# A change to a kernel

A Trainium2 kernel in raw Bass. Each change is traced through the code before it is run; then its result is given, and at the end why.

## The inputs

From the reference program:

~~~python
D_MODEL = 1024
BATCH = 1
SEQ = 512
DEPTH = 2
N_MIXERS = 2
MIX_WIDTH = D_MODEL
X_WIDTH = D_MODEL // 4
N_X_HEADS = 4
X_HEAD_DIM = X_WIDTH // N_X_HEADS
SEQ_MIX_WIDTH = MIX_WIDTH - X_WIDTH
LIN_HEAD_DIM = 128
N_LIN_HEADS = SEQ_MIX_WIDTH // LIN_HEAD_DIM
CONV_WIDTH = 4
CHUNK = 64
SB_HEAD_DIM = 64
N_SB_HEADS = SEQ_MIX_WIDTH // SB_HEAD_DIM
SB_BLOCK = 128
N_MEM = 256
D_FF = 4 * D_MODEL
EPS = 1e-6
N_A_LAYERS = (DEPTH + 1) // 2
N_B_LAYERS = DEPTH // 2
IN_A = 4 * SEQ_MIX_WIDTH + 2 * N_LIN_HEADS + X_WIDTH
IN_B = 3 * SEQ_MIX_WIDTH + X_WIDTH
DEPTH_2 = 1
HG_HEADS = 8
HG_DK = 128
HG_DV = D_MODEL // HG_HEADS
HG_KW = HG_HEADS * HG_DK
HG_VW = HG_HEADS * HG_DV
HG_CHUNK = 32
CONV_WIDTH_2 = D_MODEL
CONV_K = 31
IN_SIZES = (HG_KW, HG_KW, HG_VW, HG_VW, CONV_WIDTH_2, CONV_WIDTH_2, D_MODEL, D_MODEL)
IN_SPLITS = tuple(int(s) for s in np.cumsum(IN_SIZES)[:-1])
N_IN = sum(IN_SIZES)
PEER_HEADS = 8
PEER_NKEYS = 128
PEER_EXPERTS = PEER_NKEYS * PEER_NKEYS
def setup_inputs(seed=0):
    out = dict(first_inputs(seed))
    for name, value in second_inputs(seed + 1).items():
        if name != "x":
            out[name + "_2"] = value
    return out
def setup_inputs(seed=0):
    import zlib
    import numpy as np
    out = dict(_drawn_inputs(seed))
    spreads = {}
    factors = {'mem_norm': 3.521,
     'dt_bias_a': 8.0,
     'ada_b_2': 7.698,
     'norm1_g_2': 8.0,
     'lb_logits_2': 3.765,
     'hg_norm_g_2': 8.0,
     'conv_b_2': 64.0,
     'conv_ln_g_2': 64.0,
     'conv_ln_b_2': 64.0,
     'norm2_g_2': 40.023,
     'final_g_2': 7.812}
    for name, (base, spread) in spreads.items():
        noise = np.random.default_rng([zlib.crc32(name.encode()), seed]).standard_normal(out[name].shape)
        drawn = base * np.exp(spread * noise) if base else spread * noise
        out[name] = jnp.asarray(drawn.astype(out[name].dtype))
    for name, factor in factors.items():
        out[name] = (out[name] * factor).astype(out[name].dtype)
    return out
~~~

## The kernel

This version passes the check below. Parts that the changes do not touch are left out, as marked.

~~~python
from contextlib import ExitStack
import concourse.bass as bass
from concourse import mybir
F32 = mybir.dt.float32
F32R = mybir.dt.float32r
U32 = mybir.dt.uint32
ALU = mybir.AluOpType
ACT = mybir.ActivationFunctionType
AX_X = mybir.AxisListType.X
P = 128
SEQ = 512
D = 1024
DT = D // P
TT = SEQ // P
DEPTH = 2
XW = D // 4
# ... lines 17 to 29 left out
LEVELS = 7
HH = 8
CONV_B = 31
PH = 8
NKEY = 128
TOPK = 16
HP = 2 * PH
RING = 4
UNIT_K = 8
UNIT_N = 256
# ... lines 40 to 46 stand in the diff
class Unit:
    def __init__(self, u, src, cols, slot, load, before):
        self.u, self.src, self.cols = u, src, cols
        self.slot, self.load, self.before = slot, load, before
        self.then = None
def build(nc, a, out):
    ctx = ExitStack()
    with ctx:
        def sb(name, shape, dt=F32):
            return ctx.enter_context(nc.sbuf_tensor(name, shape, dt))
        def sem(name):
            return ctx.enter_context(nc.semaphore(name))
        ring = sb("weight_ring", [P, RING, UNIT_K * UNIT_N])
        X = sb("residual", [P, DT, SEQ])
        with nc.sbuf_tensor("split_normed", [P, DT, SEQ], F32R) as split_H:
            pass
        H = sb("normed", [P, DT, SEQ])
# ... lines 64 to 66 left out
        ARENA = 24960
        with nc.sbuf_tensor("split_arena", [P, ARENA], F32R) as split_arena:
            pass
        arena = sb("arena", [P, ARENA])
        ident = sb("ident", [P, P])
# ... lines 72 to 77 left out
        zeros = sb("zeros", [P, P])
        level_mask = sb("level_mask", [P, LEVELS, P])
# ... lines 80 to 92 left out
        memv = sb("mem_values", [P, DEPTH, 2, XW])
# ... lines 94 to 96 left out
        psum = [ctx.enter_context(nc.psum_tensor(f"bank{i}", [P, 512], F32)) for i in range(8)]
        voff = {}
        at = 0
        for name, n in VROWS:
            voff[name] = at
            at += n
        VN = at
        def vcol(name, i):
            return vec[:, voff[name] + i:voff[name] + i + 1]
        def region(off, tiles, width=SEQ):
# ... lines 107 to 112 stand in the diff
        s_mem = sem("mem_landed")
        s_vec = sem("vectors_landed")
        s_const = sem("constants_built")
# ... lines 116 to 118 left out
        count = {"aux": 0, "unit": 0}
        uses = [0] * 8
        units = []
        def aux(bank):
            count["aux"] += 1
            uses[bank] += 1
            return Tile(psum_full, count["aux"], bank, uses[bank])
        slot_units = [[] for _ in range(RING)]
        def unit(src, cols=UNIT_N, slots=RING):
            held = slot_units[len(units) % slots]
            u = Unit(len(units), src, cols, len(units) % slots, len(held) + 1, held[-1] if held else None)
            held.append(u)
            units.append(u)
            return u
# ... lines 133 to 138 stand in the diff
        ada_units, ada_tiles = [], []
        def follow(u):
# ... lines 141 to 146 left out
        def close_ada():
            first = ada_tiles[-1].end if ada_tiles else 0
# ... lines 149 to 151 left out
        def column_units(w, first, n, ada=False):
# ... lines 153 to 209 left out
        GH = 3
# ... lines 211 to 304 left out
        zga_units, zga_tiles = column_units(w2, Z_GA, D // UNIT_N)
        hg_sums = [aux(4 + h % 4) for h in range(HH)]
        ya_units, ya_tiles = column_units(a["w_a_2"][0], 0, D // UNIT_N)
        wo_units, wo_tiles = column_units(a["w_out_2"][0], 0, D // UNIT_N)
        split_units(ya_units + wo_units)
        norms.append(aux(4))
        key_turn = [aux(4 + i) for i in range(HP // 4)]
        SG = 2
        pq_units, pq_tiles, tok_turns, peer_scores = [], [], [], [[]]
        wq = k_major(a["peer_wq_2"][0])
# ... lines 315 to 321 stand in the diff
        peer_scores.append([aux(4 + i) for i in range(HP // 4)])
# ... lines 323 to 332 stand in the diff
        k_f = region(LH * SEQ, LH)
        v_f = region(2 * LH * SEQ, LH)
# ... lines 335 to 339 left out
        beta6 = arena[0:LH, A_SMALL:A_SMALL + SEQ]
        gc6 = arena[0:LH, A_SMALL + SEQ:A_SMALL + 2 * SEQ]
# ... lines 342 to 393 left out
        wide_lo = split_region(A2 + DT * SEQ, DT)
        wide_w = [split_arena[:, F2 + i * 2048:F2 + (i + 1) * 2048].rearrange("p (s n) -> p s n", n=1024) for i in range(2)]
# ... lines 396 to 411 stand in the diff
        part_u, part_f = rs[:, 0:NE].bitcast(U32), rs[:, NE:2 * NE]
# ... lines 413 to 427 stand in the diff
        rstd_ready = sem("rstd_ready")
        norm_out = sem("normed_ready")
# ... lines 430 to 479 left out
        gate2_ready = sem("output_gate_ready")
        s_keys = sem("keys_landed")
# ... lines 482 to 499 stand in the diff
            eng.wait_ge(t.sem, t.n)
        def have(eng, t):
            eng.wait_ge(bank_out[t.bank], t.use)
        def free(pe, t):
            if t.use > 1:
                pe.wait_ge(bank_out[t.bank], t.use - 1)
# ... lines 506 to 513 left out
            def link(self, ins):
                self.eng.wait_ge(self.s, self.mark(ins))
            def wait(self, n):
                self.eng.wait_ge(self.s, n)
        def bc_mid(ap, n):
            return ap.unsqueeze(1).to_broadcast([ap.shape[0], n, ap.shape[1]])
        def bc_last(ap, n):
            return ap.unsqueeze(2).to_broadcast([ap.shape[0], ap.shape[1], n])
# ... lines 522 to 536 left out
        for name, _ in VROWS:
# ... lines 538 to 540 left out
        for name, n in VROWS:
            r = 0
            while r < n:
                j, p0 = divmod(voff[name] + r, P)
# ... lines 545 to 550 stand in the diff
            sp.dma_start(x_rows, a["x"].rearrange("o (t p) d -> p (o t) d", p=P)).then_inc(s_x, 16)
            sp.dma_start(mem_rows, a["mem"].rearrange("o (t p) d -> p (o t) d", p=P)).then_inc(s_mem, 16)
            def load(u):
                if u.before:
                    sp.wait_ge(half_done, 2 * (u.before.u + 1))
                sp.dma_start(ring[:, u.slot, 0:u.src.shape[1] * u.cols].rearrange("p (k n) -> p k n", n=u.cols),
                             u.src).then_inc(landed[u.slot], 16)
            def load_mlp(l):
                up, down = k_major(a["w_up"][l]), k_major(a["w_down"][l])
                with sp.Fori(0, QUARTERS) as i:
                    for j, u in enumerate(mlps[l]["units"]):
                        src = (up[:, :, bass.ds(i * (4 * UNIT_N) + j * UNIT_N, UNIT_N)] if j < 4 else
                               down[:, bass.ds(i * QT, QT), (j - 4) * UNIT_N:(j - 3) * UNIT_N])
                        sp.wait_ge(half_done, i * 16 + 2 * (u.before.u + 1))
                        sp.dma_start(ring[:, u.slot, :].rearrange("p (k n) -> p k n", n=UNIT_N),
                                     src).then_inc(landed[u.slot], 16)
# ... lines 567 to 579 left out
            for n in range(TT):
                have(sp, out_turn[n][0])
                have(sp, out_turn[n][1])
                sp.dma_start(out[0, n * P:(n + 1) * P, :], h_tok[:, n, :]).then_inc(stored, 16)
            sp.wait_ge(stored, 16 * TT)
        @block.gpsimd
        def _(pool):
# ... lines 587 to 608 left out
            for u in ada_units:
                if u.layer == 0:
                    pool.wait_ge(landed[u.slot], 16 * u.load)
                    pool.tensor_tensor(raw(u), raw(u), bc_last(c_col[:], UNIT_N), ALU.mult).then_inc(mod_scaled, 1)
# ... lines 613 to 623 left out
            def split_half(u, h, w, waits, at):
                part = raw(u)[:, :, h * P:(h + 1) * P]
                hi, lo = [x[:, (u.split + h) % w[0].shape[1], :].rearrange("p (k n) -> p k n", n=P) for x in w]
                for s_, v in waits:
                    pool.wait_ge(s_, v)
                pool.tensor_tensor(hi, part, bc_mid(ones[:], DT), ALU.mult).then_inc(split_hi, 1)
                pool.wait_ge(split_hi, at)
                pool.tensor_tensor(lo, part, f32(hi), ALU.subtract).then_inc(split_ready, 1)
# ... lines 632 to 647 left out
            for h in range(HH):
                for lv in range(LEVELS):
                    half = 1 << lv
# ... lines 651 to 655 left out
                    mid = b[:, :, half - 1:half].to_broadcast([P, SEQ // (2 * half), half])
                    pool.tensor_tensor(dif[:, :, 0:half], mid, b[:, :, 0:half], ALU.subtract)
                    pool.tensor_tensor(dif[:, :, half:], b[:, :, half:], mid, ALU.subtract).then_inc(h_sub, 1)
# ... lines 659 to 662 left out
            for i, u in enumerate(ya_units + wo_units):
                for h in range(2):
                    t = hg[HH - 1]["o"]
# ... lines 666 to 699 stand in the diff
            def norm_sum(t, width=SEQ, sq=None):
                i = nrm[0]
                nrm[0] += 1
                free(pe, t)
                for k in range(DT):
                    pe.wait_ge(sq_ready, DT * i + k + 1)
                    m = pe.matmul(psum[t.bank][:, 0:width], ones[:], sq[:, k, :] if sq is not None else
# ... lines 707 to 709 left out
                    else:
                        m.then_inc(psum_full, 1)
            def block_of(u, k, c, n=P):
                return ring[:, u.slot, k * u.cols + c:k * u.cols + c + n]
            def project(us, tiles, rhs, width=SEQ, ready=None):
                for j, u in enumerate(us):
                    pe.wait_ge(landed[u.slot], 16 * u.load)
                    for h in range(2):
# ... lines 718 to 724 left out
                        m.then_inc(half_done, 1)
                    modulation(u.then)
            def modulation(u):
# ... lines 728 to 734 left out
                for h in range(2):
                    pe.matmul(psum[t.bank][:, c + h:c + h + 1], mod_part[u.layer][:, u.ada % 2, h * P:(h + 1) * P], ones[:, 0:1],
                              start=True, stop=True).then_inc(half_done, 1)
# ... lines 738 to 740 left out
            def turn(t, parts):
                free(pe, t)
                at = 0
# ... lines 744 to 747 left out
                m.then_inc(psum_full, 1)
            def cross_attention(l):
                c = cross[l]
                q, kk, vv = memq_of[l], memk[:, l], memv[:, l]
                def scores(x):
                    r = slice((x % 2) * XD, (x % 2) * XD + XD)
                    for b in range(2):
# ... lines 755 to 760 left out
                        m.then_inc(psum_full, 1)
# ... lines 762 to 764 left out
                for x in range(XH):
# ... lines 766 to 777 left out
                    m.then_inc(psum_full, 1)
# ... lines 779 to 783 left out
            def split_product(u, h, w, t, a_hi, a_lo, ready):
                hi, lo = [x[:, (u.split + h) % w[0].shape[1], :].rearrange("p (k n) -> p k n", n=P) for x in w]
# ... lines 786 to 850 left out
            for g, d in enumerate(delta):
                heads = range(g * GH, (g + 1) * GH)
# ... lines 853 to 1031 left out
            def hgrn_kv(h):
# ... lines 1033 to 1038 left out
                m.then_inc(psum_full, 1)
            def hgrn_out(h):
# ... lines 1041 to 1050 left out
                m.then_inc(psum_full, 1)
# ... lines 1052 to 1055 left out
            for h in range(HH):
                def gate(k):
                    u, t = zg_units[h // 2], zg_tiles[h]
                    if k == 0:
                        pe.wait_ge(landed[u.slot], 16 * u.load)
                        free(pe, t)
                    m = pe.matmul(psum[t.bank][:], block_of(u, k, (h % 2) * P), H[:, k, :], start=k == 0, stop=k == DT - 1)
                    if k == DT - 1:
                        m.then_inc(half_done, 1)
# ... lines 1065 to 1068 left out
                m.then_inc(psum_full, 1)
                if h:
                    hgrn_kv(h - 1)
                for lv in range(LEVELS):
# ... lines 1073 to 1079 left out
                    m.then_inc(psum_full, 1)
# ... lines 1081 to 1091 left out
            for us, tiles, hi, lo, base in ((ya_units, ya_tiles, split_H, mixed_lo, IN_MIXED),
                                            (wo_units, wo_tiles, merged_hi, merged_lo, IN_MERGED)):
                for j, t in enumerate(tiles):
# ... lines 1095 to 1097 left out
                    split_product(u, h, wide_w, t, hi, lo, lambda k: pe.wait_ge(in_split, base + k + 1) if j == 0 else None)
# ... lines 1099 to 1102 left out
            def key_scores(n, i):
                t = peer_scores[n][i]
                free(pe, t)
                for x in pq_tiles[4 * i:4 * i + 4]:
                    have(pe, x)
                for j in range(4):
                    m = pe.matmul(blk(psum[t.bank], j), blk(pq_f[:, 4 * i + j, :], n), blk(keys_t, 4 * i + j), start=True,
                                  stop=True)
# ... lines 1111 to 1117 stand in the diff
                        for i in range(2):
# ... lines 1119 to 1149 stand in the diff
                    for j in range(4):
                        if n == 0:
                            normed(4 * i + j)
                    turn(out_turn[n][i], [blk(H[:, 4 * i + j, :], n) for j in range(4)])
        @block.scalar
        def _(act):
# ... lines 1156 to 1163 left out
            def norm_scale(t, src, ready, width=SEQ, scale=1.0 / D, sq=None):
# ... lines 1165 to 1176 left out
                act.activation(rstd[:, 0, 0:width], rstd[:, 0, 0:width], ACT.Exp, scale=-0.5).then_inc(rstd_ready, 1)
            def head_scale(tiles, base, src, scale, ready=None, tail=None):
                def finish(i):
# ... lines 1180 to 1186 left out
                    act.activation(rstd[:, i % 2, :], rstd[:, i % 2, :], ACT.Exp, scale=-0.5).then_inc(hr_ready, 1)
# ... lines 1188 to 1194 left out
            def take(t, dst, func=ACT.Copy, width=SEQ, rows=slice(0, P)):
                full(act, t)
                act.activation(dst, psum[t.bank][rows, 0:width], func).then_inc(bank_out[t.bank], 1)
# ... lines 1198 to 1215 left out
            def mlp(l):
                m = mlps[l]
                for k in range(DT):
                    act.wait_ge(norm_out, DT * pre_mlp[l] + k + 1)
                    act.activation(in_hi[:, k, :], H[:, k, :], ACT.Copy).then_inc(in_high, 1)
# ... lines 1221 to 1338 left out
            for h in range(SH):
                if h + 1 < SH:
                    logs(h + 1)
                for j, t in enumerate(stick[h]["sum"]):
# ... lines 1343 to 1345 left out
                    act.activation(attn_f[:, TT * (h % 2) + j, j * P:], psum[t.bank][:, j * P:],
                                   ACT.Exp).then_inc(bank_out[t.bank], 1)
# ... lines 1348 to 1354 left out
            act.activation(lb[:], lb[:], ACT.Exp).then_inc(lb_exp, 1)
# ... lines 1356 to 1376 left out
            act.activation(rstd[:, 1, :], psum[ln_mean.bank][:], ACT.Copy, scale=1.0 / D).then_inc(bank_out[ln_mean.bank], 1)
# ... lines 1378 to 1389 left out
            for h in range(HH):
                e = hg[h]
                for lv in range(LEVELS):
                    act.wait_ge(h_sub, h * (LEVELS + 1) + lv + 1)
                    act.activation(h_dif[:, lv % 2, :], h_dif[:, lv % 2, :], ACT.Exp).then_inc(h_exp, 1)
# ... lines 1395 to 1400 left out
                act.activation(h_eb, hb_f[:, h, :], ACT.Exp).then_inc(h_tail, 1)
# ... lines 1402 to 1410 left out
            for k, t in enumerate(zga_tiles):
                take(t, zga_f[:, k, :], ACT.Sigmoid)
# ... lines 1413 to 1418 left out
                act.wait_ge(merged, k + 1)
                act.activation(merged_hi[:, k, :], sqb[:, k % 2, :], ACT.Copy).then_inc(in_high, 1)
# ... lines 1421 to 1427 stand in the diff
                    for n in range(TT):
# ... lines 1429 to 1447 stand in the diff
                take(out_turn[n][0], h_tok[:, n, 0:512])
        @block.vector
        def _(dve):
# ... lines 1451 to 1453 left out
            def take(t, dst, width=SEQ, rows=slice(0, P)):
                full(dve, t)
                dve.tensor_copy(dst, psum[t.bank][rows, 0:width]).then_inc(bank_out[t.bank], 1)
# ... lines 1457 to 1462 left out
            def normalize_split(gain, hi, lo, base):
                nrm[0] += 1
                dve.wait_ge(rstd_ready, nrm[0])
                for k in range(DT + 1):
# ... lines 1467 to 1469 left out
                    if k:
                        dve.wait_ge(in_high, base + k)
                        dve.tensor_tensor(lo[:, k - 1, :], H[:, k - 1, :], f32(hi[:, k - 1, :]), ALU.subtract).then_inc(
                            in_split, 1)
            def add_branch(gain):
# ... lines 1475 to 1477 left out
                for k in range(DT + 1):
# ... lines 1479 to 1481 left out
                    if k:
                        ch.wait(marks[k - 1])
                        dve.tensor_tensor(X[:, k - 1, :], X[:, k - 1, :], Y[:, k - 1, :], ALU.add).then_inc(x_ready, 1)
            def sum_modulation(u):
                if u.layer:
                    dve.wait_ge(landed[u.slot], 16 * u.load)
                    dve.tensor_tensor(raw(u), raw(u), bc_last(c_col[:], UNIT_N), ALU.mult).then_inc(mod_scaled, 1)
                dve.wait_ge(mod_scaled, u.ada + 1)
                if u.ada >= 2:
                    dve.wait_ge(half_done, 2 * (ada_units[u.ada - 2].u + 1))
                dve.tensor_reduce(mod_part[u.layer][:, u.ada % 2, :], raw(u).rearrange("p k n -> p n k"), AX_X,
                                  ALU.add).then_inc(mod_sum, 1)
            def keep_modulation(layer):
                t = ada_tiles[layer]
                full(dve, t)
                dve.tensor_tensor(ada[:].rearrange("p a k -> p (a k)")[:, t.first:t.end], psum[t.bank][:, 0:t.end - t.first],
                                  vec[:, voff["ada_b_2"] + t.first:voff["ada_b_2"] + t.end], ALU.add).then_inc(
                    bank_out[t.bank], 1)
            def mlp(l):
                m = mlps[l]
                ch.link(dve.memset(Y[:, :, :], 0.0))
                if l == 0:
                    dve.sem_inc(up_ready, 2)
                with dve.Fori(0, QUARTERS) as i:
# ... lines 1506 to 1511 left out
                    for k, t in enumerate(m["down_tiles"]):
                        dve.wait_ge(t.sem, i * 16 + t.n)
                        dve.tensor_tensor(Y[:, k, :], Y[:, k, :], psum[t.bank][:], ALU.add).then_inc(bank_out[t.bank], 1)
            def cross_attention(l):
                c = cross[l]
                for x in range(XH):
# ... lines 1518 to 1527 left out
                    dve.tensor_tensor(prob, prob, bc_last(soft[:, 3, :], NMEM), ALU.mult).then_inc(prob_ready, 1)
# ... lines 1529 to 1570 left out
            for lv in range(LEVELS):
# ... lines 1572 to 1574 left out
                s3, d3 = chunks(src), chunks(dst)
# ... lines 1576 to 1593 left out
            for g, d in enumerate(delta):
                heads = range(g * GH, (g + 1) * GH)
# ... lines 1596 to 1818 left out
            for h in range(HH):
# ... lines 1820 to 1825 left out
                dve.tensor_tensor(chunks(score), chunks(psum[t.bank]), bc_mid(ident[:], TT), ALU.mult).then_inc(
                    bank_out[t.bank], 1)
                def pairs(lv):
                    half = 1 << lv
# ... lines 1830 to 1838 left out
                    dve.tensor_tensor(v[0][:, :, half:], v[3][:, :, half:], v[1][:, :, half:], ALU.mult).then_inc(h_pairs, 1)
# ... lines 1840 to 1868 left out
            for k, t in enumerate(ya_tiles):
# ... lines 1870 to 1873 left out
                part = sqb[:, k % 2, :]
                dve.tensor_tensor(part, psum[t.bank][:], zga_f[:, k, :], ALU.mult).then_inc(bank_out[t.bank], 1)
                have(dve, t)
                dve.tensor_tensor(part, part, yb_f[:, k, :], ALU.add).then_inc(merged, 1)
# ... lines 1878 to 1880 left out
            for k, t in enumerate(wo_tiles):
                full(dve, t)
                dve.scalar_tensor_tensor(X[:, k, :], psum[t.bank][:], ada[:, 2, k:k + 1], X[:, k, :], ALU.mult,
                                         ALU.add).then_inc(bank_out[t.bank], 1)
            modulate(1)
            s3 = score_s.rearrange("p (i c) -> p i c", c=P)
            left_keys = work_a.rearrange("p (i c) -> p i c", c=P)
            left_sums = work_a.rearrange("p (h c) -> p h c", c=TOPK * TOPK)
            sums = work_b
            def best16(groups, val, idx, src, left):
                for lo in (0, 8):
                    cur = src if lo == 0 else left
# ... lines 1893 to 1917 stand in the diff
                hit4 = sums.rearrange("p (h k x) -> p h k x", k=TOPK, x=TOPK)
                for side, dst in ((0, e_first), (1, e_second)):
                    ch.link(dve.tensor_scalar(part_u[:, es], pos2, 4 if side == 0 else 15, None,
                                              ALU.logical_shift_right if side == 0 else ALU.bitwise_and))
                    ch.link(dve.tensor_copy(part_f[:, es], part_u[:, es]))
# ... lines 1923 to 1999 stand in the diff
                        k = 4 * i + j
# ... lines 2001 to 2006 stand in the diff
            normalize(X, H, lambda k: vcol("final_g_2", k))
            for n in range(TT):
                take(out_turn[n][1], h_tok[:, n, 512:1024])
_INS = ["x", "mem", "mem_norm", "norm_pre_mix", "norm_post_mix", "norm_pre_mlp", "norm_post_mlp", "w_in_a", "conv_w_a",
        "a_log_a", "dt_bias_a", "onorm_a", "w_in_b", "w_mem_kv", "w_out", "w_up", "w_down", "c_2", "ada_w_2", "ada_b_2",
        "norm1_g_2", "w_in_2", "lb_logits_2", "hg_norm_g_2", "w_a_2", "conv_w_2", "conv_b_2", "conv_ln_g_2",
        "conv_ln_b_2", "w_b_2", "w_out_2", "norm2_g_2", "peer_wq_2", "peer_keys_2", "peer_u_2", "peer_v_2", "final_g_2"]
def kernel(**inputs):
    import numpy as np
    import concourse.bacc as bacc
# ... lines 2017 to 2024 stand in the diff
    build(nc, aps, out)
    return run(nc, [arrays], core_ids=[0]).results[0]["out"]
~~~

## The check

Each version is built for the chip and then run in the instruction-level simulator with its race detector on. The run must end, and the outputs must be finite and agree with the reference within bounds. A version can fail by a data race, a semaphore race, a deadlock, NaN or inf, wrong values, a read of memory that it has not written, or a refusal by the build. The simulator fills memory that was never written with NaN and refuses most reads of bytes that still belong to an earlier tile.

## Change 1, to the kernel above

~~~diff
--- before.py
+++ after.py
@@ -40,7 +40,12 @@
 QUARTERS = 4
 QT = FF // P // QUARTERS
 HALVES = 4
-GATHER = 16
+GROUP = 4
+NE = PH * TOPK
+NROW = TT * NE
+NGRP = NROW // GROUP
+BLK_GRP = NE // GROUP
+EARLY = 64
 class Tile:
     def __init__(self, sem, n, bank, use):
         self.sem, self.n, self.bank, self.use = sem, n, bank, use
@@ -107,6 +112,7 @@
             return arena[:, off:off + tiles * width].rearrange("p (t n) -> p t n", n=width)
         landed = [sem(f"weights_landed{i}") for i in range(RING)]
         half_done = sem("half_unit_done")
+        row_done = sem("row_summed")
         psum_full = sem("psum_full")
         bank_out = [sem(f"bank_read{i}") for i in range(8)]
         s_x = sem("x_landed")
@@ -133,6 +139,9 @@
         def half_tile(u, half, bank):
             uses[bank] += 1
             return Tile(half_done, 2 * u.u + half + 1, bank, uses[bank])
+        def row_tile(n, bank):
+            uses[bank] += 1
+            return Tile(row_done, NE * (n + 1), bank, uses[bank])
         def k_major(w):
             return w.rearrange("(k p) n -> p k n", p=P)
         ADA_N = 6 * D // P
@@ -315,7 +324,7 @@
         for g in range(PH // SG):
             for j in range(SG * g, SG * (g + 1)):
                 pq_units.append(unit(wq[:, :, UNIT_N * j:UNIT_N * (j + 1)], slots=2))
-                pq_tiles += [half_tile(pq_units[-1], h, (2 * j + h) % 4) for h in range(2)]
+                pq_tiles += [half_tile(pq_units[-1], h, (2 * j + h) % 4 if g < 2 else 2 + h) for h in range(2)]
             if g == 0:
                 tok_turns = [[aux(2 * (n % 2) + i) for i in range(2)] for n in range(TT)]
             peer_scores[0].append(aux(4 + g))
@@ -323,10 +332,10 @@
         peer_back = []
         row_sums = []
         for n in range(TT):
-            row_sums.append([aux(i) for i in range(2)])
-            peer_back.append([aux(2 + i) for i in range(2)])
+            row_sums.append([row_tile(n, 2 * (n % 2) + i) for i in range(2)])
             if n + 2 < TT:
                 peer_scores.append([aux(4 + i) for i in range(HP // 4)])
+            peer_back.append([aux(2 * (n % 2) + i) for i in range(2)])
         norms.append(aux(4))
         out_turn = [[aux(2 * (n % 2) + i) for i in range(2)] for n in range(TT)]
         q_f = region(0, LH)
@@ -396,16 +405,16 @@
         mod_gain = sb("modulated_gain", [P, 2, DT])
         pq_f = region(0, HP)
         key_rows = arena[:, F2:F2 + HP * P].rearrange("p (i d) -> p i d", d=P)
-        rows = arena[:, HP * SEQ:HP * SEQ + GATHER * D].rearrange("p (s d) -> p s d", d=D)
+        h_flat = H[:, :, :].rearrange("p a n -> p (a n)")
+        row_slots = [arena[:, HP * SEQ + i * 2 * D:HP * SEQ + (i + 1) * 2 * D] for i in range(8)] + [
+            ring[:, 0, :], ring[:, 1, :], h_flat[:, 0:2 * D], h_flat[:, 2 * D:4 * D]]
         keys_t, score_s = ring[:, 2, :], ring[:, 3, :]
         work_a, work_b = [memk[:, i, :, :].rearrange("p t n -> p (t n)") for i in range(2)]
         h_tok = Y[:, :, :].rearrange("p a n -> p (a n)").rearrange("p (t d) -> p t d", d=D)
-        y_acc = H[:, :, :].rearrange("p a n -> p (a n)").rearrange("p (t d) -> p t d", d=D)
         tk = sqb[:, :, :].rearrange("p a n -> p (a n)")
         top_v = tk[:, 0:HP * TOPK].rearrange("p (i k) -> p i k", k=TOPK)
         top_i = tk[:, HP * TOPK:2 * HP * TOPK].bitcast(U32).rearrange("p (i k) -> p i k", k=TOPK)
         top_f = tk[:, 2 * HP * TOPK:3 * HP * TOPK].rearrange("p (i k) -> p i k", k=TOPK)
-        NE = PH * TOPK
         best = tk[:, 3 * HP * TOPK:3 * HP * TOPK + NE].rearrange("p (h k) -> p h k", k=TOPK)
         pos_u = tk[:, 3 * HP * TOPK + NE:3 * HP * TOPK + 2 * NE].bitcast(U32).rearrange("p (h k) -> p h k", k=TOPK)
         rs = rstd[:, :, :].rearrange("p a n -> p (a n)")
@@ -413,15 +422,12 @@
         e_first, e_second = rs[:, 2 * NE:3 * NE], rs[:, 3 * NE:4 * NE]
         gates = [rs[:, (4 + i) * NE:(5 + i) * NE] for i in range(2)]
         experts = [rs[:, (6 + i) * NE:(7 + i) * NE].bitcast(U32) for i in range(2)]
-        expert_w = sb("expert_weight", [P, NE])
         iota16 = sb("iota16", [P, TOPK])
         iota_i = sb("iota16_int", [P, TOPK], mybir.dt.int32)
-        row_ids = sb("row_ids", [P, 2, TOPK], U32)
-        dots = sb("dots", [P, TOPK])
-        row_w = sb("row_weights", [P, TOPK])
-        y_sum = y_acc[:, 2, :]
-        diag = y_acc[:, 3, :].rearrange("p (k c) -> p k c", c=P)
-        gate_pass = sb("gate_pass", [P, 1])
+        dots = sb("dots", [P, 4, GROUP])
+        row_act = sb("row_gelu", [P, 4, GROUP])
+        y_sum = memv[:, :, :, :].rearrange("p l t w -> p (l t w)")
+        diag = [sb("row_diagonals", [P, GROUP, P]), level_mask[:, 0:GROUP, :]]
         gate_sum = sb("gate_sum", [P, 2, PH])
         sq_ready = sem("square_ready")
         sq_used = sem("square_summed")
@@ -482,18 +488,11 @@
         id_ready = sem("expert_ids_ready")
         soft_in = sem("gate_logits_ready")
         soft_out = sem("gate_exp_ready")
-        row_landed = [sem(f"row_landed{i}") for i in range(GATHER)]
-        ids_copied = sem("row_ids_copied")
-        pass_done = sem("slots_passed")
-        row_free = sem("row_free")
-        odd_free = sem("odd_row_free")
+        row_landed = [sem(f"row_landed{i}") for i in range(len(row_slots))]
         diag_ready = sem("diagonals_ready")
-        dots_taken = sem("dots_kept")
-        w_copied = sem("expert_weights_copied")
-        act_in = sem("expert_dots_ready")
-        act_out = sem("expert_gelu_ready")
-        y_ready = sem("expert_sum_ready")
-        y_taken = sem("expert_sum_taken")
+        dot_ready = sem("row_dot_ready")
+        gelu_ready = sem("row_gelu_ready")
+        gate_norm = sem("gates_normalized")
         gates_act = sem("gate_logs_ready")
         tok_exp = sem("token_decay_ready")
         def full(eng, t):
@@ -545,6 +544,28 @@
                 m = min(n - r, P - p0)
                 row_parts.append((vec_rows[p0:p0 + m, j, :], row_src[name][r:r + m, :]))
                 r += m
+        slot_of, held, fill = [], [], []
+        holder = [None] * len(row_slots)
+        filled = [0] * len(row_slots)
+        for r in range(NROW):
+            s = r % 8 if r < EARLY else (r - EARLY) % len(row_slots)
+            slot_of.append(s)
+            held.append(holder[s])
+            holder[s] = r
+            filled[s] += 1
+            fill.append(filled[s])
+        search_at = {}
+        for g, at in ((1, 0), (2, 5), (3, 9)):
+            search_at[0, g] = (at, 2)
+        for g in range(PH // SG):
+            search_at[1, g] = (14 + 4 * g, 2)
+            for n in range(2, TT):
+                search_at[n, g] = (BLK_GRP * (n - 1) + 8 * g, 1)
+        PIECES = 8
+        search_end = {k: at + PIECES // pace - 1 for k, (at, pace) in search_at.items()}
+        exp_after = {e + 1: k for k, e in search_end.items()}
+        scores_after = {13: 1, **{BLK_GRP * (n - 1): n for n in range(2, TT)}}
+        norm_after = {e + 3: k for k, e in search_end.items()}
         block = ctx.enter_context(nc.Block())
         @block.sync
         def _(sp):
@@ -666,34 +687,17 @@
                     split_half(u, h, wide_w, ((landed[u.slot], 16 * u.load),
                                               (bank_out[t.bank], t.use) if i == 0 else (half_done, 2 * u.u + h - 1)),
                                u.split + h + 1)
-            pool.memset(gate_pass[:], 0.0).then_inc(pass_done, 1)
-            phase = 0
-            for n in range(TT):
-                for table in (a["peer_u_2"][0], a["peer_v_2"][0]):
-                    if phase % 2 == 0 and n:
-                        pool.wait_ge(odd_free, PH + n * NE // 2)
-                    with pool.Fori(0, PH // 2) as i:
-                        pool.wait_ge(pass_done, i * 9 + (phase * 36 + 1))
-                        pool.wait_ge(id_ready, i + (n * (PH // 2) + 1))
-                        pool.tensor_tensor(gate_pass[:], zeros[:, 0:1], zeros[:, 0:1], ALU.add).then_inc(pass_done, 1)
-                        for half in range(2):
-                            ch2 = pool.tensor_copy(row_ids[:, half, :],
-                                                   experts[n % 2][:, bass.ds(i * (2 * TOPK) + half * TOPK, TOPK)])
-                            ch2.then_inc(ids_copied, 1)
-                            for k in range(TOPK):
-                                if k % 4 == 0:
-                                    if k == 0:
-                                        pool.wait_ge(ids_copied, i * 2 + (phase * PH + half + 1))
-                                    pool.wait_ge(row_free, i * (2 * TOPK) + (phase * NE + half * TOPK + k + 4))
-                                    if phase % 2:
-                                        pool.wait_ge(odd_free, i * TOPK + (n * NE // 2 + half * TOPK // 2 + k // 2 + 2))
-                                    pool.wait_ge(pass_done, i * 9 + (phase * 36 + half * 4 + k // 4 + 2))
-                                    pool.tensor_tensor(gate_pass[:], zeros[:, 0:1], zeros[:, 0:1], ALU.add).then_inc(
-                                        pass_done, 1)
-                                pool.indirect_dma_start(rows[:, k, :], None, table,
-                                                        bass.IndirectOffsetOnAxis(ap=row_ids[:, half, k:k + 1], axis=0)
-                                                        ).then_inc(row_landed[k], 16)
-                    phase += 1
+            for r in range(NROW):
+                n, c = divmod(r, NE)
+                if c % (SG * TOPK) == 0:
+                    pool.wait_ge(id_ready, n * (PH // SG) + c // (SG * TOPK) + 1)
+                if held[r] is not None:
+                    pool.wait_ge(row_done, held[r] + 1)
+                elif slot_of[r] >= 8:
+                    pool.wait_ge(half_done, 2 * (pq_units[-1].u + 1))
+                pool.indirect_dma_start(row_slots[slot_of[r]], None, a["peer_uv"],
+                                        bass.IndirectOffsetOnAxis(ap=experts[n % 2][:, c:c + 1], axis=0)
+                                        ).then_inc(row_landed[slot_of[r]], 16)
         @block.tensor
         def _(pe):
             nrm = [0]
@@ -1111,7 +1115,26 @@
                 m.then_inc(psum_full, 1)
             for t in key_turn:
                 have(pe, t)
-            for g in range(PH // SG):
+            def sum_rows(i):
+                n = i // BLK_GRP
+                pe.wait_ge(diag_ready, GROUP * (i + 1))
+                if i % BLK_GRP == 0:
+                    for t in row_sums[n]:
+                        free(pe, t)
+                for j in range(GROUP):
+                    r = GROUP * i + j
+                    for t, c in zip(row_sums[n], (0, 512)):
+                        m = pe.matmul(psum[t.bank][:], diag[i % 2][:, j, :], row_slots[slot_of[r]][:, D + c:D + c + 512],
+                                      start=r % NE == 0, stop=r % NE == NE - 1)
+                    m.then_inc(row_done, 1)
+            def query_tile(x):
+                u, h, t = pq_units[x // 2], x % 2, pq_tiles[x]
+                pe.wait_ge(landed[u.slot], 16 * u.load)
+                free(pe, t)
+                for k in range(DT):
+                    m = pe.matmul(psum[t.bank][:], block_of(u, k, h * P), H[:, k, :], start=k == 0, stop=k == DT - 1)
+                m.then_inc(half_done, 1)
+            for g in range(2):
                 project(pq_units[SG * g:SG * (g + 1)], pq_tiles[2 * SG * g:2 * SG * (g + 1)], H, ready=normed if g == 0 else None)
                 if g == 0:
                     for n in range(TT):
@@ -1119,31 +1142,24 @@
                             turn(tok_turns[n][i], [blk(H[:, 4 * i + j, :], n) for j in range(4)])
                 key_scores(0, g)
             pre[0] += 1
+            for i in range(2 * SG * 2):
+                sum_rows(i)
+                query_tile(2 * SG * 2 + i)
+                if i % (2 * SG) == 2 * SG - 1:
+                    key_scores(0, 2 + i // (2 * SG))
             for i in range(HP // 4):
                 key_scores(1, i)
-            pe.sem_inc(odd_free, PH)
             for n in range(TT):
-                for t in row_sums[n]:
-                    free(pe, t)
-                    pe.matmul(psum[t.bank][:], zeros[:], level_mask[:, 0:TT, :].rearrange("p l c -> p (l c)"), start=True, stop=False)
-                with pe.Fori(0, PH) as i:
-                    for k in range(1, TOPK, 2):
-                        if k == 1:
-                            pe.wait_ge(diag_ready, i + (n * PH + 1))
-                        pe.wait_ge(row_landed[k], i * 16 + 16 * ((2 * n + 1) * PH + 1))
-                        for t, c in zip(row_sums[n], (0, 512)):
-                            m = pe.matmul(psum[t.bank][:], diag[:, k // 2, :], rows[:, k, c:c + 512], start=False, stop=False)
-                        m.then_inc(odd_free, 1)
-                pe.wait_ge(y_ready, n + 1)
-                for t, c in zip(row_sums[n], (0, 512)):
-                    pe.matmul(psum[t.bank][:], ident[:], y_acc[:, 0, c:c + 512], start=False, stop=False)
-                    pe.matmul(psum[t.bank][:], ident[:], y_acc[:, 1, c:c + 512], start=False, stop=True).then_inc(psum_full, 1)
+                for i in range(max(BLK_GRP * n, 2 * SG * 2) + (n > 0), BLK_GRP * (n + 1)):
+                    sum_rows(i)
+                    if i % BLK_GRP == BLK_GRP // 2 and n + 2 < TT:
+                        for x in range(HP // 4):
+                            key_scores(n + 2, x)
+                if n + 1 < TT:
+                    sum_rows(BLK_GRP * (n + 1))
                 for i in range(2):
                     have(pe, row_sums[n][i])
                     turn(peer_back[n][i], [y_sum[:, (4 * i + j) * P:(4 * i + j + 1) * P] for j in range(4)])
-                if n + 2 < TT:
-                    for i in range(HP // 4):
-                        key_scores(n + 2, i)
             norm_sum(norms[5])
             for n in range(TT):
                 for i in range(2):
@@ -1421,7 +1437,11 @@
             norm_scale(norms[4], X, lambda eng, k: have(eng, wo_tiles[k]))
             for i, t in enumerate(key_turn):
                 take(t, keys_t[:, 512 * i:512 * (i + 1)])
-            for g in range(PH // SG):
+            def gate_exp(n, g):
+                es = slice(SG * g * TOPK, SG * (g + 1) * TOPK)
+                act.wait_ge(soft_in, n * (PH // SG) + g + 1)
+                act.activation(gates[n % 2][:, es], gates[n % 2][:, es], ACT.Exp).then_inc(soft_out, 1)
+            for g in range(2):
                 for i in range(2 * SG * g, 2 * SG * (g + 1)):
                     take(pq_tiles[i], pq_f[:, i, :])
                 if g == 0:
@@ -1429,19 +1449,33 @@
                         for i in range(2):
                             take(tok_turns[n][i], h_tok[:, n, 512 * i:512 * (i + 1)])
                 take(peer_scores[0][g], score_s[:, 512 * g:512 * (g + 1)])
-            for n in range(TT + 1):
-                if n:
-                    act.wait_ge(soft_in, 4 * n)
-                    act.activation(gates[(n - 1) % 2], gates[(n - 1) % 2], ACT.Exp).then_inc(soft_out, 1)
-                if 0 < n < TT:
-                    act.wait_ge(id_ready, 4 * n)
-                    for i, t in enumerate(peer_scores[n]):
-                        take(t, score_s[:, 512 * i:512 * (i + 1)])
-                if n:
-                    act.wait_ge(act_in, n)
-                    act.activation(expert_w[:], expert_w[:], ACT.Gelu).then_inc(act_out, 1)
-                    for i, t in enumerate(row_sums[n - 1]):
-                        take(t, y_sum[:, 512 * i:512 * (i + 1)])
+            gate_exp(0, 0)
+            for i in range(NGRP):
+                act.wait_ge(dot_ready, GROUP * (i + 1))
+                act.activation(row_act[:, i % 4, :], dots[:, i % 4, :], ACT.Gelu).then_inc(gelu_ready, 1)
+                if i < 4 * SG:
+                    x = 4 * SG + i
+                    take(pq_tiles[x], pq_f[:, x, :])
+                    if i % (2 * SG) == 2 * SG - 1:
+                        g = 2 + i // (2 * SG)
+                        take(peer_scores[0][g], score_s[:, 512 * g:512 * (g + 1)])
+                if i in exp_after:
+                    gate_exp(*exp_after[i])
+                if i in scores_after:
+                    n = scores_after[i]
+                    act.wait_ge(id_ready, n * (PH // SG))
+                    for x, t in enumerate(peer_scores[n]):
+                        take(t, score_s[:, 512 * x:512 * (x + 1)])
+                if i % BLK_GRP == 0 and i:
+                    for x, t in enumerate(row_sums[i // BLK_GRP - 1]):
+                        if x == 0 and i > BLK_GRP:
+                            for b in peer_back[i // BLK_GRP - 2]:
+                                full(act, b)
+                        take(t, y_sum[:, 512 * x:512 * (x + 1)])
+            for b in peer_back[TT - 2]:
+                full(act, b)
+            for x, t in enumerate(row_sums[TT - 1]):
+                take(t, y_sum[:, 512 * x:512 * (x + 1)])
             log_exp_table()
             norm_scale(norms[5], X, lambda eng, k: eng.wait_ge(x_ready, 4 * DT + 1))
             for n in range(TT):
@@ -1893,25 +1927,33 @@
                     for i in range(groups):
                         ch.mark(dve.max(val[:, i, lo:lo + 8], cur[:, i, :]))
                     m = ch.n
+                    if groups > 2:
+                        yield
                     for i in range(groups):
                         ch.wait(m - groups + 1 + i)
                         ch.mark(dve.max_index(idx[:, i, lo:lo + 8], val[:, i, lo:lo + 8], cur[:, i, :]))
                         if lo == 0:
                             ch.mark(dve.match_replace(left[:, i, :], val[:, i, lo:lo + 8], cur[:, i, :], -3.0e38))
                     ch.wait(ch.n)
+                    if groups > 2 and lo == 0:
+                        yield
             def search(n, g):
                 halves = slice(2 * SG * g, 2 * SG * (g + 1))
                 heads = slice(SG * g, SG * (g + 1))
                 es = slice(SG * g * TOPK, SG * (g + 1) * TOPK)
                 ne = SG * TOPK
-                best16(2 * SG, top_v[:, halves, :], top_i[:, halves, :], s3[:, halves, :], left_keys)
+                have(dve, peer_scores[n][g])
+                yield from best16(2 * SG, top_v[:, halves, :], top_i[:, halves, :], s3[:, halves, :], left_keys)
                 ch.link(dve.tensor_copy(top_f[:, halves, :], top_i[:, halves, :]))
                 pair = top_v[:, halves, :].rearrange("p (h s) k -> p h s k", s=2)
                 grid = [P, SG, TOPK, TOPK]
+                yield
                 ch.link(dve.tensor_tensor(sums.rearrange("p (h x y) -> p h x y", x=TOPK, y=TOPK),
                                           pair[:, :, 0, :].unsqueeze(3).to_broadcast(grid),
                                           pair[:, :, 1, :].unsqueeze(2).to_broadcast(grid), ALU.add))
-                best16(SG, best[:, heads, :], pos_u[:, heads, :], sums.rearrange("p (h c) -> p h c", c=TOPK * TOPK), left_sums)
+                yield from best16(SG, best[:, heads, :], pos_u[:, heads, :], sums.rearrange("p (h c) -> p h c", c=TOPK * TOPK),
+                                  left_sums)
+                yield
                 pos2 = pos_u[:, heads, :].rearrange("p h k -> p (h k)")
                 ids = top_f[:, halves, :].rearrange("p (h s) k -> p h s k", s=2)
                 hit = sums.rearrange("p (e x) -> p e x", x=TOPK)
@@ -1923,77 +1965,20 @@
                     ch.link(dve.tensor_tensor(hit, bc_mid(iota16[:], ne), bc_last(part_f[:, es], TOPK), ALU.is_equal))
                     ch.link(dve.tensor_tensor(hit4, hit4, ids[:, :, side, :].unsqueeze(2).to_broadcast(grid), ALU.mult))
                     ch.link(dve.tensor_reduce(dst[:, es], hit, AX_X, ALU.add))
+                    yield
                 ch.link(dve.scalar_tensor_tensor(e_first[:, es], e_first[:, es], float(NKEY), e_second[:, es], ALU.mult,
                                                  ALU.add))
                 dve.tensor_copy(experts[n % 2][:, es], e_first[:, es]).then_inc(id_ready, 1)
                 dve.tensor_tensor(gates[n % 2][:, es].rearrange("p (h k) -> p h k", k=TOPK), best[:, heads, :],
                                   best[:, heads, 0:1].to_broadcast([P, SG, TOPK]), ALU.subtract).then_inc(soft_in, 1)
-            for t in tok_turns[0] + tok_turns[1] + tok_turns[2] + tok_turns[3]:
-                have(dve, t)
-            dve.sem_inc(row_free, GATHER)
-            have(dve, peer_scores[0][0])
-            search(0, 0)
-            def row_dots(n, first, count):
-                phase = 2 * n
-                with dve.Fori(0, count) as i:
-                    dve.wait_ge(dots_taken, i + (n * PH + first + 1))
-                    for k in range(TOPK):
-                        dve.wait_ge(row_landed[k], i * 16 + 16 * (phase * PH + first + 1))
-                        dve.tensor_tensor_reduce(rows[:, k, :], rows[:, k, :], h_tok[:, n, :], 1.0, 0.0, ALU.mult, ALU.add,
-                                                 dots[:, k:k + 1]).then_inc(row_free, 1)
-                    dve.wait_ge(row_free, i * TOPK + (GATHER + phase * NE + (first + 1) * TOPK))
-                    dve.tensor_scalar(expert_w[:, bass.ds(i * TOPK + first * TOPK, TOPK)], dots[:], 1.0, None,
-                                      ALU.mult).then_inc(dots_taken, 1)
-            dve.sem_inc(dots_taken, 1)
-            for n in range(TT):
-                if n:
-                    row_dots(n, 0, PH)
-                else:
-                    at = 0
-                    for g in range(1, PH // SG):
-                        row_dots(n, at, SG * g - 1 - at)
-                        at = SG * g - 1
-                        have(dve, peer_scores[0][g])
-                        search(0, g)
-                    row_dots(n, at, PH - at)
-                dve.wait_ge(dots_taken, PH * (n + 1) + 1)
-                dve.sem_inc(act_in, 1)
-                g3 = gates[n % 2].rearrange("p (h k) -> p h k", k=TOPK)
-                dve.wait_ge(soft_out, n + 1)
-                ch.link(dve.tensor_reduce(gate_sum[:, 0, :], g3, AX_X, ALU.add))
-                ch.link(dve.reciprocal(gate_sum[:, 1, :], gate_sum[:, 0, :]))
-                ch.link(dve.tensor_tensor(g3, g3, bc_last(gate_sum[:, 1, :], TOPK), ALU.mult))
-                if n:
-                    for t in row_sums[n - 1]:
-                        have(dve, t)
-                ch.link(dve.memset(y_acc[:, 0:2, :], 0.0))
-                dve.wait_ge(act_out, n + 1)
-                ch.link(dve.tensor_tensor(expert_w[:], expert_w[:], gates[n % 2], ALU.mult))
-                phase = 2 * n + 1
-                for g in range(PH // SG):
-                    with dve.Fori(0, SG) as i:
-                        at = GATHER + phase * NE + g * SG * TOPK
-                        dve.wait_ge(row_free, i * TOPK + at)
-                        dve.tensor_scalar(row_w[:], expert_w[:, bass.ds(i * TOPK + g * SG * TOPK, TOPK)], 1.0, None,
-                                          ALU.mult).then_inc(w_copied, 1)
-                        dve.wait_ge(w_copied, i + (n * PH + g * SG + 1))
-                        dve.wait_ge(odd_free, i * (TOPK // 2) + (PH + (n * PH + g * SG) * TOPK // 2))
-                        dve.tensor_tensor(diag, bc_mid(ident[:], TOPK // 2),
-                                          bc_last(row_w[:].rearrange("p (k two) -> p k two", two=2)[:, :, 1], P),
-                                          ALU.mult).then_inc(diag_ready, 1)
-                        for k in range(0, TOPK, 2):
-                            dve.wait_ge(row_free, i * TOPK + (at + k - 2))
-                            dve.wait_ge(row_landed[k], i * 16 + 16 * (phase * PH + g * SG + 1))
-                            part = y_acc[:, k // 2 % 2, :]
-                            dve.scalar_tensor_tensor(part, rows[:, k, :], row_w[:, k:k + 1], part, ALU.mult, ALU.add).then_inc(
-                                row_free, 2)
-                    if n + 1 < TT:
-                        if g == 0:
-                            for t in peer_scores[n + 1]:
-                                have(dve, t)
-                        search(n + 1, g)
-                dve.wait_ge(row_free, GATHER + (phase + 1) * NE)
-                dve.sem_inc(y_ready, 1)
+            def normalize_gates(n, g):
+                heads = slice(SG * g, SG * (g + 1))
+                g3 = gates[n % 2].rearrange("p (h k) -> p h k", k=TOPK)[:, heads, :]
+                dve.wait_ge(soft_out, n * (PH // SG) + g + 1)
+                ch.link(dve.tensor_reduce(gate_sum[:, 0, heads], g3, AX_X, ALU.add))
+                ch.link(dve.reciprocal(gate_sum[:, 1, heads], gate_sum[:, 0, heads]))
+                ch.link(dve.tensor_tensor(g3, g3, bc_last(gate_sum[:, 1, heads], TOPK), ALU.mult))
+            def add_rows(n):
                 for i, t in enumerate(peer_back[n]):
                     full(dve, t)
                     for j in range(4):
@@ -2001,6 +1986,41 @@
                         m = dve.scalar_tensor_tensor(blk(X[:, k, :], n), blk(psum[t.bank], j), ada[:, 5, k:k + 1],
                                                      blk(X[:, k, :], n), ALU.mult, ALU.add)
                     m.then_inc(bank_out[t.bank], 1)
+            def diagonals(i):
+                n, c = divmod(GROUP * i, NE)
+                dve.wait_ge(gelu_ready, i + 1)
+                if i >= 2:
+                    dve.wait_ge(row_done, GROUP * (i - 1))
+                for j in range(GROUP):
+                    dve.tensor_scalar(diag[i % 2][:, j, :], ident[:], row_act[:, i % 4, j:j + 1],
+                                      gates[n % 2][:, c + j:c + j + 1], ALU.mult, ALU.mult).then_inc(diag_ready, 1)
+            for t in tok_turns[0] + tok_turns[1] + tok_turns[2] + tok_turns[3]:
+                have(dve, t)
+            for _ in search(0, 0):
+                pass
+            normalize_gates(0, 0)
+            walk = iter(())
+            for i in range(NGRP):
+                for j in range(GROUP):
+                    r = GROUP * i + j
+                    row = row_slots[slot_of[r]][:, 0:D]
+                    dve.wait_ge(row_landed[slot_of[r]], 16 * fill[r])
+                    dve.tensor_tensor_reduce(row, row, h_tok[:, r // NE, :], 1.0, 0.0, ALU.mult, ALU.add,
+                                             dots[:, i % 4, j:j + 1]).then_inc(dot_ready, 1)
+                    if j == 0 and i:
+                        diagonals(i - 1)
+                    if i in norm_after and j == 1:
+                        normalize_gates(*norm_after[i])
+                    if i % BLK_GRP == 2 and i > BLK_GRP and j == 1:
+                        add_rows(i // BLK_GRP - 1)
+                    for (n, g), (at, pace) in search_at.items():
+                        if at <= i <= search_end[n, g]:
+                            if i == at and j == 0:
+                                walk = search(n, g)
+                            if j % 2 == 1 and (pace == 2 or j == 1):
+                                next(walk, None)
+            diagonals(NGRP - 1)
+            add_rows(TT - 1)
             for t in peer_back[TT - 1]:
                 have(dve, t)
             dve.sem_inc(x_ready, 1)
@@ -2017,8 +2037,9 @@
     from concourse.bass_utils import run_bass_kernel_spmd as run
     nc = bacc.Bacc("TRN2", target_bir_lowering=False, num_devices=1)
     arrays, aps = {}, {}
-    for name in _INS:
-        arr = np.ascontiguousarray(inputs[name])
+    tables = {"peer_uv": np.concatenate([inputs["peer_u_2"][0], inputs["peer_v_2"][0]], axis=1)}
+    for name in [n for n in _INS if n not in ("peer_u_2", "peer_v_2")] + ["peer_uv"]:
+        arr = np.ascontiguousarray(tables[name] if name in tables else inputs[name])
         arrays["in_" + name] = arr
         aps[name] = nc.dram_tensor("in_" + name, arr.shape, F32, kind="ExternalInput").ap()
     out = nc.dram_tensor("out", (1, SEQ, D), F32, kind="ExternalOutput").ap()
~~~

### Trace

1. Hunks in diff order.
 - Constants: `GATHER` goes; `GROUP`=4, `NE`=128, `NROW`=512, `NGRP`=128, `BLK_GRP`=32, `EARLY`=64.
 - New semaphore `row_done` and `row_tile`.
 - PSUM: `pq_tiles` for g≥2 on banks 2 and 3; `row_sums` on banks 0/1 or 2/3 by parity; `peer_back` is allocated after `peer_scores[n+2]`.
 - Memory: 12 `row_slots` (8 arena, ring 0 and 1, two halves of H); `dots` and `row_act` are [P,4,4]; `y_sum` is in `memv`; `diag` is one new buffer plus `level_mask[:, 0:4]`.
 - Semaphores: many removed; `dot_ready`, `gelu_ready`, `gate_norm` added.
 - Schedule tables: `slot_of`, `held`, `fill`, `search_at`, `exp_after`, `scores_after`, `norm_after`.
 - Pool: unrolled gathers from `peer_uv`.
 - PE: `sum_rows`, `query_tile`, reordered key scores.
 - ACT: a 128-group loop.
 - DVE: `search` becomes a generator, interleaved with the dots.
 - Host: tables concatenated into 2048-wide rows.

2. Operands and space. Arena slots end at 8192 + 8·2048 = 24576, below 24960. Each ring slot holds 2048 words, and H holds 4096. `memv` holds 2·2·256 = 1024 words, the size of `y_sum`. New SBUF is about 2 KiB of diagonals less the removed small tensors, so growth is small. Each matmul output is 512 fp32, one bank.

3. Slot reuse: can a gather overwrite a row still read? For r=8, slot 0, `held`=0, and the pool waits `row_done` 1. PE posts that after both matmuls of row 0, which followed `diag_ready`, which followed GELU, which followed the dot. r=72 is the first use of slot 8, with `held` None, so the pool waits `half_done` for the last query unit; that is after all reads of ring 0, ring 1 and H by the projections. A middle row, r=100, has slot 0 and held row 88. Last, r=511 has slot 447%12=3 and held row 499. Each slot has its own landing semaphore, and the refill follows the earlier landing, which avoids the shared-semaphore hazard the Trainium skill describes under "Why a DMA increments its semaphore by 16 and not by 1". Closed.

4. PSUM order. The `aux` order after the queries is scores[1], scores[2], back[0], scores[3], back[1], back[2], back[3]. PE issues scores[1], scores[2] at i=16, `sum_rows(32)`, back[0], scores[3] at i=48, `sum_rows(64)`, back[1]. The counts match. `row_sums[1]` on banks 2/3 follows the last query tiles there, and `free` covers it.

5. Does a generator finish in 8 pieces? `best16` with 4 groups yields 3 times, then once before the sums, once after the second `best16`, and twice over the sides: 7 yields, and the eighth `next` runs the tail. `search(0,1)` at pace 2 covers groups 0..3, and pace 1 takes 8 groups. `id_ready` 2 comes in group 3, before row 32 is needed. Correct count.

6. Early cross-engine order. Search (0,2) starts in DVE group 5 at j=1 with `have(dve, peer_scores[0][2])`. ACT takes those scores at i=3, after `dot_ready` 16, and PE issues them after `sum_rows(3)`, whose diagonals come at DVE group 4, j=0. All of that is before group 5, so it runs. (0,3): group 9 against ACT i=7. Runs. `scores_after[13]` = 1: ACT waits `dot_ready` 56, complete at the end of DVE group 13, and `id_ready` 4, posted in group 12. DVE asks for them in group 14. One group of margin, so no cycle.

7. Gates. `exp_after` puts (0,1) at ACT i=4 and `norm_after` at DVE group 6; gate columns 32..63 are first used by `diagonals(8)` in group 9. For (1,3): end 29, exp at 30, norm at group 32, used from `diagonals(56)`. Closed.

8. Is the margin of step 6 kept for blocks 2 and 3? `**{BLK_GRP * (n - 1): n for n in range(2, TT)}` gives 32:2 and 64:3. `search_at[n, g] = (BLK_GRP * (n - 1) + 8 * g, 1)` gives (2,0) at 32 and (3,0) at 64. Take and search now carry the same group number.

9. Run group 32 on DVE. At j=0, r=128: dot, `dot_ready` 129, `diagonals(31)` waits `gelu_ready` 32, which ACT posts at i=31 from `dot_ready` 128; then `walk = search(2, 0)`. At j=1, r=129: dot, `dot_ready` 130; `normalize_gates(1, 3)` waits `soft_out` 8, posted by ACT at i=30. Then `j % 2 == 1 and (pace == 2 or j == 1)` holds and `next(walk)` emits the generator's first instruction, `have(dve, peer_scores[2][0])`, a wait on `bank_out[4]` for that tile's use.

10. Who raises `bank_out[4]` to that use? Only ACT's `take(t, score_s[...])` under `scores_after[32]`. In ACT's program, iteration 32 opens with `act.wait_ge(dot_ready, GROUP * (i + 1))`, i.e. 132, and the take comes after it. The dots for rows 130 and 131 are DVE instructions behind the wait of step 9. Value reached: 130; needed: 132.

11. Could something else release either side? `dot_ready` is incremented only by `tensor_tensor_reduce` on DVE in the printed code. Bank 4's uses are counted exactly: scores[1] is one use earlier, and its release at ACT i=13 leaves the count one short. The next use, `norms[5]`, comes later still. ACT and DVE each run their own stream in order, and the Trainium skill's PSUM page calls their queues strict FIFO, so DVE cannot pull row 130 past its wait. The cycle closes: DVE waits for ACT's take, ACT waits for DVE's dots.

12. Remaining places, briefly. `diag[1]` reuse waits `row_done` 4(i-1), the end of group i-2. `dots` slot i%4 is rewritten in group i+4, after `diagonals(i)` waited for its GELU. `y_sum` rewrites wait for the preceding `peer_back` pair to be full. `experts[0]` is rewritten at group 39, after every row of block 0 has landed.

13. Weighing. The reuse of slots, banks and gates closes. The cycle in group 32 depends on no timing and is met on every schedule, with block 1 not summed and no output stored. The forecast is a hang between the vector and scalar streams at row 130.

Verdict before the run: it deadlocks (chance of passing: 3 in 100).

### Result

The version deadlocked.

~~~text
DeadlockException: Deadlock detected!
simulate(): machine quiescent with 16 timeline(s) still parked — deadlock:
  core 0 I-10786: parked on SemWait { wait: SyncWait { sync_type: semaphore, id: 193, ant_name: Some("diagonals_ready"), wait_mode: sem_ge_imm, wait_value: Some(132), wait_reg: None }, receive_overhead_ns: 12 }
  core 0 I-13971: parked on SemWait { wait: SyncWait { sync_type: semaphore, id: 194, ant_name: Some("row_dot_ready"), wait_mode: sem_ge_imm, wait_value: Some(132), wait_reg: None }, receive_overhead_ns: 8 }
  core 0 I-18288: parked on SemWait { wait: SyncWait { sync_type: semaphore, id: 111, ant_name: Some("bank_read4"), wait_mode: sem_ge_imm, wait_value: Some(110), wait_reg: None }, receive_overhead_ns: 7 }
[cut]
~~~

## Trying a fix

Steps 9 to 11 hold. "bank_read4" 110 is DVE's `have` on `peer_scores[2][0]`, "row_dot_ready" 132 is ACT opening group 32, and "diagonals_ready" 132 is PE in `sum_rows(32)`; the message is cut. The printed entry 64:3 repeats the slip. Both takes need one group of lead.

~~~diff
--- before.py
+++ after.py
@@ -565,5 +565,5 @@
         search_end = {k: at + PIECES // pace - 1 for k, (at, pace) in search_at.items()}
         exp_after = {e + 1: k for k, e in search_end.items()}
-        scores_after = {13: 1, **{BLK_GRP * (n - 1): n for n in range(2, TT)}}
+        scores_after = {13: 1, **{BLK_GRP * (n - 1) - 1: n for n in range(2, TT)}}
         norm_after = {e + 3: k for k, e in search_end.items()}
         block = ctx.enter_context(nc.Block())
~~~

ACT now takes the scores at groups 31 and 63, needing `dot_ready` 128 and 256, complete before DVE asks in groups 32 and 64. Their `id_ready` waits, 8 and 12, are met in groups 29 and 63, and PE issues the scores after `sum_rows(16)` and `sum_rows(48)`. No memory or count changes. The main risk is a race or wrong value in the later blocks, which the hang kept from running; the recounted bank order there closes. Chance of passing: 87 in 100.

The patched version passed the check.

The run confirms both takes with their one group of lead; the 63 entry was not tested alone, and a chip run was not made. The patch cures the cycle and drops no wait or part of the change; the scalar stream only takes the scores one group sooner. Taking them ahead of that iteration's `dot_ready` wait would also serve. "Steps 9 to 11 hold" is too wide: step 11's "next use, `norms[5]`" is false; scores[3] comes first.

## Why change 1 failed

In an in-order stream, a wait can be met only if none of the increments it needs depends, directly or through other engines, on an instruction behind that wait. Before the change the scalar takes of blocks 1 to 3 stood, in their own iteration, behind waits only on `soft_in`, `id_ready` and the scores themselves, ahead of that iteration's `act_in`, so no dot behind the vector wait was needed. A chip would be expected to hang too (not run): the Trainium skill's page on debugging hangs names unsatisfiable semaphore waits as a cause.

The trace in hindsight. The forecast was right. Steps 8 to 11 decided it.

Step 11 has one false detail: "The next use, `norms[5]`, comes later still". The next use of bank 4 after scores[2] is scores[3], allocated by `aux(4 + i)` at n=1, and `norms[5]` follows it. The conclusion stands, because scores[3] is scheduled on the tensor engine at i=48 and its take at scalar i=64 in the failing version, which never reached either, and at 63 in the patched version.

The first result bears out step 6 for block 1: the run passed group 14 and stopped at 32. The 110 for bank 4 rests on left-out allocations and was not computed in the trace.

To carry over. When a static schedule interleaves two in-order engines, compare for every scheduled item the position of the consumer's wait with the increments that the producer needs first; an equal group number can close a cycle if the consumer waits partway through that group.
